# A change to a kernel

A Trainium2 kernel in raw Bass. Each change is traced through the code before it is run; then its result is given, and at the end why.

## The inputs

From the reference program:

~~~python
D_MODEL = 1024
BATCH = 1
SEQ = 512
DEPTH = 2
N_SUB = 3
HALF_STEP = 0.5
D_FF = 2816
CONV_WIDTH = 4
EPS = 1e-6
LRU_WIDTH = D_MODEL
LRU_HEADS = 8
LRU_BLOCK = LRU_WIDTH // LRU_HEADS
LRU_C = 8.0
SSD_WIDTH = D_MODEL
SSD_HEADDIM = 64
SSD_HEADS = SSD_WIDTH // SSD_HEADDIM
SSD_GROUPS = 2
SSD_STATE = 128
SSD_CHUNK = 128
SSD_CONV_DIM = SSD_WIDTH + 2 * SSD_GROUPS * SSD_STATE
HYB_SPLITS = (LRU_WIDTH, 2 * LRU_WIDTH, 2 * LRU_WIDTH + SSD_WIDTH, 2 * LRU_WIDTH + SSD_WIDTH + SSD_CONV_DIM)
HYB_IN = HYB_SPLITS[-1] + SSD_HEADS
HYB_OUT = LRU_WIDTH + SSD_WIDTH
MLSTM_WIDTH = 2 * D_MODEL
MLSTM_HEADS = 4
MLSTM_HEADDIM = MLSTM_WIDTH // MLSTM_HEADS
MLSTM_QKV_BLOCK = 4
MLSTM_CHUNK = 64
N_EVEN = (DEPTH + 1) // 2
N_ODD = DEPTH // 2
DEPTH_2 = 1
HEAD_DIM = 64
ATTN_GROUPS = ((128, 1), (512, 4), (2048, 16))
ATTN_HEADS_PER_GROUP = 4
ATTN_HEADS = ATTN_HEADS_PER_GROUP * len(ATTN_GROUPS)
ATTN_WIDTH = ATTN_HEADS * HEAD_DIM
ATTN_BLOCK = 128
ROPE_THETA = 500000.0
def setup_inputs(seed=0):
    out = dict(first_inputs(seed))
    for name, value in second_inputs(seed + 1).items():
        if name != "x":
            out[name + "_2"] = value
    return out
def setup_inputs(seed=0):
    import zlib
    import numpy as np
    out = dict(_drawn_inputs(seed))
    spreads = {}
    factors = {'lru_ba': 8.0,
     'lru_bx': 8.0,
     'ssd_conv_b': 2.992,
     'ssd_d': 3.202,
     'mlstm_conv_b': 3.139,
     'mlstm_norm_g': 2.741,
     'mlstm_skip': 4.074,
     'norm_mix_post_2': 3.839,
     'norm_ffn_pre_2': 3.513,
     'norm_ffn_post_2': 4.148,
     'iclr_a0_2': 5.989,
     'gn_w_2': 4.386,
     'gn_b_2': 8.0}
    for name, (base, spread) in spreads.items():
        noise = np.random.default_rng([zlib.crc32(name.encode()), seed]).standard_normal(out[name].shape)
        drawn = base * np.exp(spread * noise) if base else spread * noise
        out[name] = __import__('jax').numpy.asarray(drawn.astype(out[name].dtype))
    for name, factor in factors.items():
        out[name] = (out[name] * factor).astype(out[name].dtype)
    return out
~~~

## The kernel

This version passes the check below. Parts that the changes do not touch are left out, as marked.

~~~python
from contextlib import ExitStack, contextmanager, nullcontext
import numpy as np
import concourse.bass as bass
from concourse import mybir
F32 = mybir.dt.float32
F32R = mybir.dt.float32r
I32 = mybir.dt.int32
ALU = mybir.AluOpType
ACT = mybir.ActivationFunctionType
AX_X = mybir.AxisListType.X
P = 128
S = 512
# ... lines 13 to 32 left out
ML_H = 4
MLC = 2 * D // P
HC = MLC // ML_H
# ... lines 36 to 61 left out
        self.sem, self.base = sem, 0
# ... lines 63 to 76 left out
    K.stage_sems = []
# ... lines 78 to 82 left out
    K.stage_sems = None
def open_block(K):
    K.block_scope = K.nc.Block()
    K.block = K.block_scope.__enter__()
def close_block(K):
    K.block_scope.__exit__(None, None, None)
    K.block = None
    if K.retired:
        retire(K, K.retired)
        K.retired = []
# ... lines 93 to 96 left out
def setup(nc, ctx, dram):
    K = Core()
    K.nc, K.dram, K.ctx = nc, dram, ctx
    K.top = [nc.sbuf_base]
# ... lines 101 to 104 left out
        K.top[0] = (K.top[0] + 31) // 32 * 32
# ... lines 106 to 108 left out
    K.at, K.sb = at, sb
    K.stage_sems, K.block, K.retired = None, None, []
    def sem(name):
        if K.stage_sems is None:
            return ctx.enter_context(nc.semaphore(name))
        K.stage_sems.append(nc.alloc_semaphore(name=name))
        return K.stage_sems[-1]
    K.sem = sem
    K.count = lambda name: Count(K.sem(name))
    K.cols_at, ncols = column_map()
    K.x = sb("residual", [P, DC, S])
    K.h_at = (K.top[0] + 31) // 32 * 32
    K.h_hi = sb("h_hi", [P, DC, S], F32R)
    K.h_lo_at = (K.top[0] + 31) // 32 * 32
    K.h_lo = sb("h_lo", [P, DC, S], F32R)
    K.w_raw_at = (K.top[0] + 31) // 32 * 32
    K.w_raw = sb("w_raw", [P, RING, KB_MAX * P])
    K.w_hi_at = (K.top[0] + 31) // 32 * 32
    K.w_hi = sb("w_hi", [P, SPLIT, KB_MAX * P], F32R)
    K.w_lo_at = (K.top[0] + 31) // 32 * 32
    K.w_lo = sb("w_lo", [P, SPLIT, KB_MAX * P], F32R)
    K.cols = sb("cols", [P, ncols])
    K.consts = sb("consts", [P, NCONST])
    K.mods = sb("mods", [P, 192])
    K.gain = sb("gain", [P, DC])
    K.coef = sb("coef", [P, DC])
    K.c_act = sb("c_act", [P, 16])
    K.c_turn = sb("c_turn", [P, ADA_TURNS * DC])
    K.arena = (K.top[0] + 31) // 32 * 32
    K.ident = K.consts[:, 0:P]
    K.ones = K.consts[:, P:2 * P]
    K.causal = K.consts[:, 2 * P:3 * P]
    K.ps = [nc.alloc_psum_tensor(f"bank{i}", [P, S], F32) for i in range(8)]
    K.w_loaded = [K.sem(f"w_loaded{i}") for i in range(RING)]
    K.hi_done = K.count("w_hi_done")
    K.lo_done = K.count("w_lo_done")
    K.tile_mm = K.count("tile_mm")
    K.bank_free = K.count("bank_free")
    K.ada_loaded, K.ada_base = [K.sem(f"ada_loaded{i}") for i in range(2)], 0
    K.ada_step, K.ada_mm, K.ada_out = K.count("ada_step"), K.count("ada_mm"), K.count("ada_out")
    K.sq_done, K.sq_added = K.count("sq_done"), K.count("sq_added")
    K.rms_sum, K.rms_step, K.rms_root, K.rms_row = (K.count("rms_" + n) for n in ("sum", "step", "root", "row"))
    K.scaled, K.h_hi_done, K.h_ready, K.x_written = (K.count(n) for n in ("h_scaled", "h_hi_done", "h_ready", "x_written"))
    K.rs, K.pad4 = sb("rms_rs", [P, NT]), sb("rms_pad", [P, NT])
    K.final_small = [sb(n, [P, NT]) for n in ("final_r", "final_both")]
    K.t = at("h_scaled", [P, DC, S], F32, K.h_lo_at)
    K.arena = (K.top[0] + 31) // 32 * 32
    K.coef_done = K.count("coef_done")
    K.silu_done, K.gu_hi_done, K.gu_lo_done = K.count("silu_done"), K.count("gu_hi_done"), K.count("gu_lo_done")
    K.tile0 = 0
# ... lines 159 to 161 left out
def col(K, name, i=0, n=1):
    a, _ = K.cols_at[name]
    return K.cols[:, a + i:a + i + n]
def load_tile(K, sp, w, kb, t, slot, value):
    if value is not None:
        sp.wait_ge(K.lo_done.sem, value)
    sp.dma_start(K.w_raw[:, slot, 0:kb * P], w[bass.ds(t, 1)].rearrange("o p n -> p (o n)")).then_inc(K.w_loaded[slot], 16)
def split_hi(K, act, kb, slot, half, g):
    act.wait_ge(K.w_loaded[slot], 16 * (g // RING + 1) if isinstance(g, int) else (g + (RING - slot)) * (16 // RING))
    act.wait_ge(K.tile_mm.sem, g + PRIMED - 1)
    K.nc.scalar.activation(K.w_hi[:, half, 0:kb * P], K.w_raw[:, slot, 0:kb * P], ACT.Copy).then_inc(K.hi_done.sem, 1)
def split_lo(K, dve, kb, slot, half, g):
    dve.wait_ge(K.hi_done.sem, g + PRIMED + 1)
    K.nc.vector.tensor_tensor(K.w_lo[:, half, 0:kb * P], K.w_raw[:, slot, 0:kb * P],
                              K.w_hi[:, half, 0:kb * P].bitcast(F32), ALU.subtract).then_inc(K.lo_done.sem, 1)
# ... lines 177 to 187 left out
def gemm(K, w, kb, n_tiles, nxt, mm, pe_wait, act_evac=None, dve_evac=None, turn=4, post=None, side=None, head=None, squares=None, fetched=RING, fetch=RING, aside=None, slots_free=None, dve_first=None):
# ... lines 189 to 193 left out
    with one_block(K) as block:
        @block.sync
        def _(sp):
# ... lines 197 to 206 left out
            def body(i, last):
                for j in range(turn):
# ... lines 209 to 211 left out
                    elif nxt is not None and j - turn + RING < fetch:
# ... lines 213 to 219 left out
        def _(act):
            if head:
                head.act(act, lambda: split_hi(K, act, kb, 1 % RING, 1 % SPLIT, g0 + 1))
            def body(i, last):
                for j in range(turn):
# ... lines 225 to 230 left out
                    elif nxt is not None:
# ... lines 232 to 238 left out
        def _(dve):
# ... lines 240 to 243 left out
            def body(i, last):
                for j in range(turn):
# ... lines 246 to 251 left out
                    elif nxt is not None:
# ... lines 253 to 259 left out
        def _(pe):
            if head:
                head.pe(pe)
            def weights(j, k):
                return K.w_hi[:, j % SPLIT, k * P:(k + 1) * P], K.w_lo[:, j % SPLIT, k * P:(k + 1) * P]
# ... lines 265 to 325 left out
    for c in (K.hi_done, K.lo_done, K.tile_mm):
# ... lines 327 to 331 left out
        self.K, self.group, self.turn = K, group, 0
# ... lines 333 to 349 left out
        K, v = self.K, self.K.nc.vector
# ... lines 351 to 372 left out
        K = self.K
# ... lines 374 to 379 left out
        K = self.K
# ... lines 381 to 385 left out
def first_block(K, first):
# ... lines 387 to 398 left out
    K.sq_added.base = PRIMED
    with nc.Block() as block:
# ... lines 401 to 412 left out
        def _(act):
            act.wait_ge(loaded, 32)
            nc.scalar.activation(K.c_act[:], K.cols[:, K.cols_at["c"][0]:K.cols_at["c"][0] + 16], ACT.Silu).then_inc(silu_done, 1)
            nc.scalar.activation(tiny[:, 4:5], K.consts[:, 0:1], ACT.Copy).then_inc(K.hi_done.sem, PRIMED)
            act.wait_ge(K.tile_mm.sem, PRIMED)
            split_hi(K, act, first[1], 0, 0, 0)
            act.wait_ge(x_loaded, 16)
            for c in range(DC):
                squares.by_act(act, K.x[:, c:c + 1, :], c, c % 2)
        @block.gpsimd
        def _(pool):
            nc.gpsimd.memset(tiny[:, 7:8], 0.0).then_inc(K.sq_added.sem, PRIMED)
            squares.clear(pool)
            for c in range(DC - 1):
                squares.add(pool, c, c % 2)
        @block.vector
        def _(dve):
            v = nc.vector
            v.memset(tiny[:, 0:1], 0.0).then_inc(K.lo_done.sem, PRIMED)
            v.memset(tiny[:, 1:2], 0.0).then_inc(K.tile_mm.sem, PRIMED)
            v.memset(tiny[:, 2:3], 0.0).then_inc(K.bank_free.sem, PRIMED)
            v.memset(tiny[:, 3:4], 0.0).then_inc(K.ada_out.sem, 1)
            for n, c in enumerate((K.prod_done, K.conv_step)):
                v.memset(tiny[:, 5 + n:6 + n], 0.0).then_inc(c.sem, 2 * PRIMED)
            dve.wait_ge(silu_done, 1)
            own = ADA_FIRST - (ADA_GROUPS - ADA_TURNS)
            turns = K.c_turn[:].rearrange("p (t k) -> p t k", k=DC)
            v.tensor_copy(turns[:, 0:own, :], K.c_act[:, None, 0:DC].to_broadcast([P, own, DC]))
            v.tensor_copy(turns[:, own:, :], K.c_act[:, None, DC:2 * DC].to_broadcast([P, ADA_TURNS - own, DC]))
            link = Chain(dve, step)
            for n, g in enumerate(range(ADA_UP_FRONT)):
                dve.wait_ge(ada_loaded[n], 16)
                for k in range(2 * ADA_TILES):
                    block_k = ada[n][:, k // 2, (k % 2) * S:(k % 2 + 1) * S]
                    if k == 0:
                        link(v.tensor_scalar(acc[:, n], block_k, K.c_act[:, k:k + 1], None, ALU.mult))
                    else:
                        link(v.scalar_tensor_tensor(acc[:, n], block_k, K.c_act[:, k:k + 1], acc[:, n], ALU.mult, ALU.add))
            split_lo(K, dve, first[1], 0, 0, 0)
            dve.wait_ge(reduced, n_up)
            for n, g in enumerate(range(ADA_UP_FRONT)):
                a = K.cols_at["ada_b"][0] + 4 * g
                v.tensor_tensor(K.mods[:, 4 * g:4 * g + 4], mod_ps[:, 4 * n:4 * n + 4], K.cols[:, a:a + 4], ALU.add).then_inc(out, 1)
            dve.wait_ge(out, n_up)
        @block.tensor
        def _(pe):
            pe.wait_ge(loaded, 32)
            for n in range(n_up):
                pe.wait_ge(step.sem, 2 * ADA_TILES * (n + 1))
                for m in range(4):
                    last = nc.tensor.matmul(mod_ps[:, 4 * n + m:4 * n + m + 1], acc[:, n, m * P:(m + 1) * P],
                                            K.ones[:, 0:1], start=True, stop=True)
                last.then_inc(reduced, 1)
    for c in (K.hi_done, K.lo_done, K.tile_mm, K.bank_free):
        c.base = PRIMED
    K.ada_out.base = 1
    squares.advance()
    for c in (K.prod_done, K.conv_step):
        c.base = 2 * PRIMED
class Squares:
    def __init__(self, K, name, base, per=2, gain=None):
        self.K, self.per = K, per
        self.gain = K.cols_at[gain][0] if gain else None
        self.n = 2 if gain else 1
        self.sq = [K.at(f"sq_{name}{n}", [P, 2, S], F32, base + 3 * n * S * 4) for n in range(self.n)]
        self.acc = [K.at(f"sq_acc_{name}{n}", [P, S], F32, base + (3 * n + 2) * S * 4) for n in range(self.n)]
    def clear(self, pool):
        for acc in self.acc:
            self.K.nc.gpsimd.memset(acc[:], 0.0).then_inc(self.K.sq_added.sem, 1)
    def by_act(self, act, src, o, slot):
        A = self.K.nc.scalar.activation
        act.wait_ge(self.K.sq_added.sem, self.K.sq_added(self.n * o))
        A(self.sq[0][:, slot:slot + 1, :], src, ACT.Square).then_inc(self.K.sq_done.sem, 1)
        if self.gain is not None:
            A(self.sq[1][:, slot:slot + 1, :], src, ACT.Square, scale=self.K.cols[:, bass.ds(self.gain + o, 1)]).then_inc(self.K.sq_done.sem, 1)
    def by_dve(self, dve, src, o, slot):
        dve.wait_ge(self.K.sq_added.sem, self.K.sq_added(o))
        self.K.nc.vector.tensor_tensor(self.sq[0][:, slot:slot + 1, :], src, src, ALU.mult).then_inc(self.K.sq_done.sem, 1)
    def add(self, pool, o, slot):
        K = self.K
        for n in range(self.n):
            pool.wait_ge(K.sq_done.sem, K.sq_done(self.n * o + n + 1))
            pool.wait_ge(K.sq_added.sem, K.sq_added(self.n * o + n + 1))
            K.nc.gpsimd.tensor_tensor(self.acc[n][:], self.acc[n][:], self.sq[n][:, slot, :], ALU.add).then_inc(K.sq_added.sem, 1)
    def advance(self):
        self.K.sq_done.base += DC * self.n
# ... lines 499 to 507 stand in the diff
        pe.wait_ge(K.sq_added.sem, K.sq_added(0))
        for n, (acc, _) in enumerate(self.parts):
# ... lines 510 to 525 stand in the diff
        K.nc.scalar.activation(K.rs[:], K.ps[self.SUM][:, 0:NT], ACT.Sqrt, bias=col(K, "eps"), scale=1.0 / D).then_inc(K.rms_root.sem, 1)
    def rms_dve(self, dve):
        K, v = self.K, self.K.nc.vector
        dve.wait_ge(K.rms_root.sem, K.rms_root(1))
        v.reciprocal(K.rs[:], K.rs[:]).then_inc(K.rms_step.sem, 1)
    def rms_advance(self):
        K = self.K
        for c in (K.rms_sum, K.rms_step, K.rms_root, K.rms_row):
            c.base += 1
class Modulated(Rms):
    def __init__(self, K, gain, scale, shift):
        super().__init__(K)
        self.gain, self.scale, self.shift = gain, scale, shift
    def pe(self, pe):
        self.rms_pe(pe)
    def act(self, act, second_weights):
        K = self.K
        self.rms_act(act)
        second_weights()
        for c in range(DC):
            act.wait_ge(K.scaled.sem, K.scaled(c + 1))
            K.nc.scalar.activation(K.h_hi[:, c, :], K.t[:, c, :], ACT.Identity, bias=self.shift[:, c:c + 1]).then_inc(K.h_hi_done.sem, 1)
    def dve(self, dve, second_weights):
        K, v = self.K, self.K.nc.vector
        dve.wait_ge(K.bank_free.sem, K.bank_free(0))
        if K.x_written.base:
            dve.wait_ge(K.x_written.sem, K.x_written(0))
        v.scalar_tensor_tensor(K.gain[:], self.scale, 1.0, self.gain, ALU.add, ALU.mult).then_inc(K.x_written.sem, 1)
        self.rms_dve(dve)
        second_weights()
        dve.wait_ge(K.x_written.sem, K.x_written(1))
        dve.wait_ge(K.rms_row.sem, K.rms_row(1))
        for c in range(DC):
            v.scalar_tensor_tensor(K.t[:, c, :], K.x[:, c, :], K.gain[:, c:c + 1], K.ps[self.ROW][:], ALU.mult, ALU.mult).then_inc(K.scaled.sem, 1)
        for c in range(DC):
            dve.wait_ge(K.h_hi_done.sem, K.h_hi_done(c + 1))
            v.scalar_tensor_tensor(K.h_lo[:, c, :], K.t[:, c, :], self.shift[:, c:c + 1], K.h_hi[:, c, :].bitcast(F32),
                                   ALU.add, ALU.subtract).then_inc(K.h_ready.sem, 1)
    def advance(self):
        self.rms_advance()
        self.K.x_written.base += 1
# ... lines 567 to 573 stand in the diff
        self.own_root, self.own_r, self.own_row, self.own_copied, self.own_scaled = (K.sem(f"final_{n}") for n in ("root", "r", "row", "row_copied", "scaled"))
        self.r, self.both = K.final_small
    def pe(self, pe):
        K, mm = self.K, self.K.nc.tensor.matmul
        self.rms_pe(pe)
        for t in range(NT):
            last = mm(K.ps[self.OWN][:, t * P:(t + 1) * P], self.r[:, t:t + 1].to_broadcast([P, P]), K.ident, start=True, stop=True)
        last.then_inc(self.own_row, 1)
    def rms_act(self, act):
        K, A = self.K, self.K.nc.scalar.activation
        act.wait_ge(K.rms_sum.sem, K.rms_sum(1))
        A(self.r[:], K.ps[self.SUM][:, 0:NT], ACT.Sqrt, bias=col(K, "eps"), scale=1.0 / D).then_inc(self.own_root, 1)
        act.wait_ge(self.own_r, 3)
        A(K.rs[:], self.both[:], ACT.Sqrt, bias=col(K, "eps"), scale=1.0 / D).then_inc(K.rms_root.sem, 1)
    def rms_dve(self, dve):
        K, v = self.K, self.K.nc.vector
        dve.wait_ge(K.x_written.sem, K.x_written(1))
        v.tensor_tensor(K.gain[:], K.gain[:], self.final, ALU.mult).then_inc(K.x_written.sem, 1)
        dve.wait_ge(self.own_root, 1)
        v.reciprocal(self.r[:], self.r[:]).then_inc(self.own_r, 1)
        dve.wait_ge(self.own_r, 1)
        v.tensor_tensor(self.both[:], self.r[:], K.ps[self.SUM][:, NT:2 * NT], ALU.mult).then_inc(self.own_r, 1)
        dve.wait_ge(self.own_r, 2)
        v.tensor_tensor(self.both[:], self.both[:], self.r[:], ALU.mult).then_inc(self.own_r, 1)
        dve.wait_ge(K.rms_root.sem, K.rms_root(1))
        v.reciprocal(K.rs[:], K.rs[:]).then_inc(self.own_r, 1)
        dve.wait_ge(self.own_r, 4)
        v.tensor_tensor(K.rs[:], K.rs[:], self.r[:], ALU.mult).then_inc(K.rms_step.sem, 1)
        dve.wait_ge(K.x_written.sem, K.x_written(2))
    def act(self, act, second_weights):
        super().act(act, second_weights)
        act.wait_ge(self.own_row, 1)
        self.K.nc.scalar.activation(self.row[:], self.K.ps[self.OWN][:], ACT.Copy).then_inc(self.own_copied, 1)
    def loads(self, sp):
        pass
    def loads_last(self, sp):
        pass
    def pe_last(self, pe):
        pass
    def act_last(self, act):
        pass
    def pool(self, pool):
        K = self.K
        pool.wait_ge(self.own_copied, 1)
        pool.wait_ge(K.scaled.sem, K.scaled(DC))
        for c in range(DC):
            K.nc.gpsimd.tensor_tensor(K.x[:, c, :], K.x[:, c, :], self.row[:], ALU.mult).then_inc(self.own_scaled, 1)
            pool.wait_ge(self.own_scaled, c + 1)
            K.nc.gpsimd.tensor_scalar(K.x[:, c, :], K.x[:, c, :], self.final[:, c:c + 1], None, ALU.mult)
    def advance(self):
        super().advance()
        self.K.x_written.base += 1
# ... lines 626 to 631 stand in the diff
        def _(pe):
            rms.rms_pe(pe)
        @block.scalar
        def _(act):
            rms.rms_act(act)
            if squares:
                for c in range(DC):
                    act.wait_ge(K.x_written.sem, K.x_written(c + 2))
                    squares.by_act(act, K.x[:, c:c + 1, :], c, c % 2)
        if squares:
            @block.gpsimd
            def _(pool):
                pool.wait_ge(K.rms_row.sem, K.rms_row(1))
                squares.clear(pool)
                for c in range(DC - 1):
                    squares.add(pool, c, c % 2)
        if store:
            @block.sync
            def _(sp):
                for c in range(DC):
                    sp.wait_ge(K.x_written.sem, K.x_written(c + 2))
                    sp.dma_start(K.dram["out"][:, c, :], K.x[:, c, :]).then_inc(store, 16)
                sp.wait_ge(store, 16 * DC)
        @block.vector
        def _(dve):
            v = nc.vector
            v.tensor_tensor(K.gain[:], gain, gate, ALU.mult).then_inc(K.x_written.sem, 1)
            rms.rms_dve(dve)
            dve.wait_ge(K.rms_row.sem, K.rms_row(1))
            dve.wait_ge(K.x_written.sem, K.x_written(1))
            for c in range(DC):
                v.scalar_tensor_tensor(t[:, c, :], src[:, c, :], K.gain[:, c:c + 1], K.ps[rms.ROW][:], ALU.mult, ALU.mult).then_inc(K.scaled.sem, 1)
                dve.wait_ge(K.scaled.sem, K.scaled(c + 1))
                v.tensor_tensor(K.x[:, c, :], K.x[:, c, :], t[:, c, :], ALU.add).then_inc(K.x_written.sem, 1)
    rms.rms_advance()
    K.x_written.base += DC + 1
    K.scaled.base += DC
    if squares:
        squares.advance()
def swiglu(K, name, w_gu, w_down, nxt, head, gate, ada=None, double=False):
    nc = K.nc
    sil_done, guhi_done = K.silu_done, K.gu_hi_done
    gu_hi = K.at(f"{name}_gu_hi", [P, FC, S], F32R, K.arena)
    gu_lo = K.at(f"{name}_gu_lo", [P, FC, S], F32R, K.arena + FC * S * 4)
    sil = K.at(f"{name}_sil_t", [P, 2, S], F32, K.arena + 2 * FC * S * 4)
    prod = K.at(f"{name}_prod_t", [P, 2, S], F32, K.arena + 2 * FC * S * 4 + 2 * S * 4)
    side = Modulation(K, ada, K.arena + 2 * FC * S * 4 + 4 * S * 4) if ada else None
    done = K.prod_done
    def mm(k, j):
        return K.h_hi[:, k, :], K.h_lo[:, k, :], j, k == 0, k == DC - 1
    def pe_wait(pe, i, j, t):
        if j % 2 == 0:
            pe.wait_ge(done.sem, done(2 * i + j // 2 - 1))
    def act_evac(act, i, j, t, mm_done):
        f = 2 * i + j // 2
        if j % 2 == 0:
            act.wait_ge(K.tile_mm.sem, mm_done)
            act.wait_ge(done.sem, done(f - 1))
            nc.scalar.activation(sil[:, j // 2, :], K.ps[j][:], ACT.Silu).then_inc(sil_done.sem, 1)
        else:
            act.wait_ge(done.sem, done(f + 1))
            nc.scalar.activation(gu_hi[:, bass.ds(f, 1), :], prod[:, j // 2:j // 2 + 1, :], ACT.Copy).then_inc(guhi_done.sem, 1)
    def dve_evac(dve, i, j, t, mm_done):
        f = 2 * i + j // 2
        if j % 2 == 1:
            dve.wait_ge(K.tile_mm.sem, mm_done)
            dve.wait_ge(sil_done.sem, sil_done(f + 1))
            nc.vector.tensor_tensor(prod[:, j // 2, :], sil[:, j // 2, :], K.ps[j][:], ALU.mult).then_inc(done.sem, 1)
            dve.wait_ge(guhi_done.sem, guhi_done(f + 1))
            nc.vector.tensor_tensor(gu_lo[:, bass.ds(f, 1), :], prod[:, j // 2:j // 2 + 1, :],
                                    gu_hi[:, bass.ds(f, 1), :].bitcast(F32), ALU.subtract).then_inc(K.gu_lo_done.sem, 1)
    gemm(K, w_gu, DC, 2 * FC, (w_down, KB_MAX), mm, pe_wait, act_evac, dve_evac, side=side, head=head)
    low = K.gu_lo_done(0)
    for c in (done, sil_done, guhi_done, K.gu_lo_done):
        c.base += FC
    def mm2(k, j):
        kc = (j % 2) * KB_MAX + k
        return gu_hi[:, kc, :], gu_lo[:, kc, :], j // 2, kc == 0, kc == FC - 1
    project(K, w_down, KB_MAX, 2, mm2, nxt, gate, 0.5, Squares(K, name, K.h_at, gain="final_g" if double else None), side=side,
            ready=lambda pe, j: pe.wait_ge(K.gu_lo_done.sem, low + FC - 1 + j % 2))
def root_table(K, act):
    K.nc.scalar.activation(K.pad4[:], K.consts[:, 0:NT], ACT.Sqrt)
def project(K, w, kb, tpo, mm, nxt, gate, half, squares, turn=4, side=None, ready=None):
# ... lines 715 to 742 left out
def conv_evacs(K, raw, dst, dst0, o0, weights, bias, n_all, ring=True, lead=CONV - 1):
# ... lines 744 to 769 left out
def stream_out(K, w, n, nxt, act_evac, dve_evac=None, post=None, head=None, squares=None, fetched=RING, fetch=RING, aside=None, slots_free=None, ready=None, bank0=0):
# ... lines 771 to 777 left out
    gemm(K, w, DC, n, nxt, mm, pe_wait, act_evac, dve_evac, post=post, head=head, squares=squares,
         fetched=fetched, fetch=fetch, aside=aside, slots_free=slots_free)
# ... lines 780 to 1045 left out
    ps = [[K.ps[4 * g + n] for n in range(4)] for g in range(SSD_G)]
# ... lines 1047 to 1142 left out
def hybrid_out(K, proj, GATE, nxt, gate):
# ... lines 1144 to 1150 left out
    sq_done, sum_done, r_done, root_done, v_done, hi_done = (K.sem(f"hyb_{k}") for k in ("sq", "sum", "r", "root", "v", "hi"))
# ... lines 1152 to 1154 left out
    with one_block(K) as block:
        @block.scalar
        def _(act):
            for g in range(SSD_G):
                nc.scalar.activation(sq[:, per * g:per * (g + 1), :], proj[:, GATE + DC + per * g:GATE + DC + per * (g + 1), :], ACT.Square).then_inc(sq_done, 1)
            with act.Fori(0, DC) as c:
                nc.scalar.activation(hi[:, bass.ds(c, 1), :], proj[:, bass.ds(GATE + c, 1), :], ACT.Copy).then_inc(hi_done, 1)
# ... lines 1162 to 1164 left out
            with act.Fori(0, DC) as c:
                act.wait_ge(v_done, c + 1)
                nc.scalar.activation(hi[:, bass.ds(DC + c, 1), :], proj[:, bass.ds(GATE + DC + c, 1), :], ACT.Copy).then_inc(hi_done, 1)
# ... lines 1168 to 1170 left out
        def _(pool):
            with pool.Fori(0, DC) as c:
                pool.wait_ge(hi_done, c + 1)
# ... lines 1174 to 1182 left out
        def _(dve):
# ... lines 1184 to 1194 left out
            with dve.Fori(DC, 2 * DC) as c:
                dve.wait_ge(hi_done, c + 1)
# ... lines 1197 to 1206 left out
def mlstm(K, nxt, head, gate):
# ... lines 1208 to 1253 left out
    y_done, hi_done, lo_done = K.count("ml_y"), K.sem("ml_hi_done"), K.sem("ml_lo_done")
    free = K.bank_free
    def act_evac(act, i, j, t, mm_done):
# ... lines 1257 to 1259 left out
        nc.scalar.activation(hi[:, bass.ds(t, 1), :], xm[:, bass.ds(t, 1), ML_LEAD:], ACT.Copy).then_inc(hi_done, 1)
    def dve_evac(dve, i, j, t, mm_done):
# ... lines 1262 to 1264 left out
        dve.wait_ge(hi_done, t + 1)
# ... lines 1266 to 1278 left out
        self.K, self.M, self.silu = K, M, silu
# ... lines 1280 to 1305 left out
        K, M = self.K, self.M
# ... lines 1307 to 1311 left out
        K, M = self.K, self.M
# ... lines 1313 to 1317 left out
def ml_heads(K, M):
# ... lines 1319 to 1354 left out
    with one_block(K) as block:
        @block.tensor
        def _(pe):
# ... lines 1358 to 1399 left out
            def scores(h, parts):
                after(pe, "v", 4 * h + 4)
                for sb in parts:
# ... lines 1403 to 1412 left out
            def sums(h):
# ... lines 1414 to 1416 left out
                for t in range(NT):
                    parts = range(1) if h + 1 < ML_H else range(HC)
                    for c in parts:
                        if h + 1 == ML_H:
                            after(pe, "sq", 4 * h + c + 1)
                        last = mm(RB[:, t:t + 1], sq[:, c, tok(t)], K.ones[:, 0:1], start=c == 0, stop=c == parts[-1])
# ... lines 1423 to 1525 left out
        def _(dve):
# ... lines 1527 to 1567 left out
            def weighted(h, parts):
                for sb in parts:
# ... lines 1570 to 1629 left out
def second_block(K):
# ... lines 1631 to 1655 left out
        stream_out(K, d[w], n_tiles, (d[nxt], DC), ae, de, head=head if n == 0 else None, aside=head if n == 0 else None,
                   fetched=RING if n == 0 else RWKV_FETCH, fetch=RWKV_FETCH)
# ... lines 1658 to 1681 left out
    free, merged, hi_done, lo_done = K.bank_free, K.count("merged"), K.sem("merged_hi"), K.sem("merged_lo")
# ... lines 1683 to 1689 left out
    def act_evac(act, i, j, t, mm_done):
        act.wait_ge(merged.sem, 2 * t + 2)
        nc.scalar.activation(K.h_hi[:, bass.ds(t, 1), :], gates[:, bass.ds(t, 1), :], ACT.Copy).then_inc(hi_done, 1)
    def dve_evac(dve, i, j, t, mm_done):
# ... lines 1694 to 1700 left out
        dve.wait_ge(hi_done, t + 1)
# ... lines 1702 to 1762 left out
    norm(K, "n2f", f, col(K, "ffn_post", 0, 8), gate=gt2, store=K.stored)
# ... lines 1764 to 1780 left out
def attention(K, p1, o_hi, o_lo, base):
# ... lines 1782 to 1947 left out
    order2, ln_done, tr_done, e_done, bc_done, fin, hi_done = (K.count("atw_order"), *(K.sem("atw_" + n) for n in ("ln", "tr", "e", "bc", "fin", "hi")))
    with nc.Block() as block:
        @block.scalar
        def _(act):
# ... lines 1952 to 1954 left out
            for c in range(2):
                act.wait_ge(fin, c + 1)
                nc.scalar.activation(o_hi[:, c, :], o[:, 0, c, :], ACT.Copy).then_inc(hi_done, 1)
# ... lines 1958 to 1969 left out
        def _(dve):
# ... lines 1971 to 1997 left out
            for c in range(2):
                dve.wait_ge(hi_done, c + 1)
# ... lines 2000 to 2641 left out
        K = setup(nc, ctx, dram)
        K.prod_done = K.count("prod_done")
        K.conv_step = K.count("conv_step")
# ... lines 2645 to 2650 left out
        K.stored = K.sem("out_stored")
# ... lines 2652 to 2785 left out
~~~

## The check

Each version is built for the chip and then run in the instruction-level simulator with its race detector on. The run must end, and the outputs must be finite and agree with the reference within bounds. A version can fail by a data race, a semaphore race, a deadlock, NaN or inf, wrong values, a read of memory that it has not written, or a refusal by the build. The simulator fills memory that was never written with NaN and refuses most reads of bytes that still belong to an earlier tile.

## Change 1, to the kernel above

~~~diff
--- before.py
+++ after.py
@@ -499,9 +499,13 @@
         self.K.sq_added.base += DC * self.n
         self.K.sq_parts = [(acc, sq[:, 1, :]) for acc, sq in zip(self.acc, self.sq)]
 class Rms:
-    SUM, ROW = 4, 5
+    SUM, ROW, IDLE = 4, 5, 6
     def __init__(self, K):
-        self.K, self.parts = K, K.sq_parts
+        self.K, self.parts, self.followed = K, K.sq_parts, True
+    def keep_busy(self, n):
+        w = self.K.w_hi[:, 0, :]
+        for _ in range(n if self.followed else 0):
+            self.K.nc.tensor.matmul(self.K.ps[self.IDLE][:], w[:, 0:P], w[:, 0:S], start=True, stop=True)
     def rms_pe(self, pe):
         K, mm = self.K, self.K.nc.tensor.matmul
         total = K.ps[self.SUM]
@@ -510,16 +514,21 @@
             for t in range(NT):
                 a = n * NT + t
                 mm(total[:, a:a + 1], acc[:, t * P:(t + 1) * P], K.ones[:, 0:1], start=a == 0, stop=False, skip_group_check=True)
+        if self.followed:
+            pe.wait_ge(K.hi_done.sem, K.hi_done(1))
+        self.keep_busy(3)
         pe.wait_ge(K.sq_done.sem, K.sq_done(0))
         for n, (_, end) in enumerate(self.parts):
             for t in range(NT):
                 a = n * NT + t
                 last = mm(total[:, a:a + 1], end[:, t * P:(t + 1) * P], K.ones[:, 0:1], start=False, stop=True, skip_group_check=True)
         last.then_inc(K.rms_sum.sem, 1)
+        self.keep_busy(4)
         pe.wait_ge(K.rms_step.sem, K.rms_step(1))
         for t in range(NT):
             last = mm(K.ps[self.ROW][:, t * P:(t + 1) * P], K.rs[:, t:t + 1].to_broadcast([P, P]), K.ident, start=True, stop=True)
         last.then_inc(K.rms_row.sem, 1)
+        self.keep_busy(8)
     def rms_act(self, act):
         K = self.K
         act.wait_ge(K.rms_sum.sem, K.rms_sum(1))
@@ -567,7 +576,7 @@
         for c in (self.K.scaled, self.K.h_hi_done, self.K.h_ready):
             c.base += DC
 class FinalModulated(Modulated):
-    OWN = 6
+    OWN, IDLE = 6, 3
     def __init__(self, K, gain, scale, shift, final, row):
         super().__init__(K, gain, scale, shift)
         self.final, self.row = final, row
@@ -626,6 +635,7 @@
 def norm(K, name, src, gain, gate, squares=None, store=None):
     nc = K.nc
     rms = Rms(K)
+    rms.followed = store is None
     t = K.t
     with one_block(K) as block:
         @block.tensor
~~~

### Trace

1. The diff in order.
 - Hunk 1: `Rms` gains `IDLE = 6`, `self.followed = True` and `keep_busy(n)`. It issues n matmuls reading `K.w_hi[:, 0, :]` (columns 0:128 stationary, 0:512 moving) and writing all of bank IDLE.
 - Hunk 2: `rms_pe` gains a PE wait on `K.hi_done(1)` and three `keep_busy` calls of 3, 4 and 8. The sum is in bank 4 and the row in bank 5.
 - Hunk 3: `FinalModulated` gets `OWN, IDLE = 6, 3`.
 - Hunk 4: `norm` sets `rms.followed = store is None`.

2. Operand legality. `K.w_hi` is `[P, SPLIT, KB_MAX * P]` in F32R. `mm2` uses `(j % 2) * KB_MAX + k`, with the last index FC - 1 = 21, so KB_MAX is 11 and a row of one half has 1408 columns; 0:512 lies inside. Stationary is 128 by 128, moving 128 by 512. The output is `K.ps[6][:]`, `[P, 512]` F32 = 2048 bytes, exactly one bank. The Trainium skill's PSUM page limits a matmul output to one bank of 512 fp32, which this meets. Both operands are F32R in SBUF.

3. Are those 512 columns written before the first read? In `first_block`, ACT adds PRIMED to `hi_done`, then `split_hi(K, act, first[1], 0, 0, 0)` writes half 0 and adds 1. Afterwards `c.base = PRIMED`, so `hi_done(1)` is PRIMED + 1, exactly the value reached. Tile widths visible are DC = 8 blocks (1024 columns) or 11 blocks (1408), both above 512. The data is a finite weight copy.

4. Later gemms. The `nxt` branches in ACT and DVE handle the following gemm's tiles, and the base advances afterward at `for c in (K.hi_done, K.lo_done, K.tile_mm)`. The head's second weight is `split_hi(..., 1 % RING, 1 % SPLIT, g0 + 1)`, so tile g0 is already split into half 0 before the head. The new wait names tile g0. The tail lines are left out, but the head's tile numbering fixes this arrangement.

5. Can the added wait close a cycle? The split of tile g0 waits for its load and for `tile_mm >= g0 + PRIMED - 1`, matmuls of the previous gemm that PE issued before entering `rms_pe`. ACT issues it before `rms_act`, whose wait is `rms_sum(1)`. In a head, the split of g0 + 1 comes after `rms_act`, but PE asks only for g0. So PE does not wait on something ACT issues behind `rms_sum`. In the last norm there may be no following gemm; `followed` is False with `store`, skipping both the wait and the matmuls. The call `norm(K, "n2f", ..., store=K.stored)` is that one.

6. Can half 0 be overwritten while idle matmuls read it? With two halves, the next writer is the split of g0 + 2, which waits `tile_mm.sem >= (g0 + 2) + PRIMED - 1 = g0 + PRIMED + 1`, the completion of tile g0. That matmul is behind every `keep_busy` on PE. The Trainium skill's TensorE page says matmuls start and complete in program order, so the reads of a norm and of the following head both end before the increment. The g0 + 1 split writes half 1. DVE only reads half 0 for the low part. These two reads of half 0 in SBUF need no order between them.

7. Does `hi_done(1)` admit a semaphore race? Its printed increments come from ACT's splits in queue order, and PRIMED from ACT in `first_block`. The wait is for base + 1. A later split of g0 + 1 may raise it to base + 2, but the earlier one has then completed on the same queue, described as strict FIFO. No clear of it is printed; `stage_sems` does not hold it, since `K.hi_done` is made while `stage_sems` is None.

8. Does bank 6 meet another engine? During `Modulated`, DVE reads `K.ps[self.ROW]` (5) and ACT reads `K.ps[self.SUM]` (4). `norm` is the same. The swiglu gemm uses banks j = 0..3 and its project uses j // 2 = 0, 1. `stream_out` has a `bank0` parameter; if a caller with squares and 8 tiles used 4, bank 6 would hold tile 6 of 8 at the end. The first `keep_busy` follows `sq_added(0)`, which covers the adds for c = 0..6 of the previous squares, hence their squares and evacuations. That leaves tile 7, bank 7. The bank of `Modulation` and the project's body are left out; no printed line puts them in 6.

9. SSD uses `K.ps[4 * g + n]`, all eight banks. Its output feeds `hybrid_out` and then the projection whose squares the next head needs, so its reads of bank 6 precede `sq_added(0)` through data. In `ml_heads` the same chain through the projection applies. `first_block` ends its own `nc.Block()` after DVE has waited for `out`, which covers reads of `mod_ps`.

10. `FinalModulated`. ACT reads bank 6 as OWN into `row`, after PE's `own_row`. With IDLE 6 the matmuls would touch the same bank; here they go to 3. Is bank 3 free? The double squares come from a swiglu project, banks 0 and 1. Bank 3 was last read by DVE in the w_gu gemm for the product of j = 3. The project's `ready` waits `low + FC - 1 + j % 2`; at odd j this is low + FC, so PE has seen the last `gu_lo`, which is behind that product on DVE. Bank 3 is closed. Later gemm tile 3 writes it from PE, in order.

11. Accumulation. SUM in bank 4 opens with `start=a == 0` and continues after three idle matmuls. Their `start=True` clears bits of bank 6 or 3 only; the skill states that the zero region is one bank. The group in bank 4 survives. ROW in bank 5 is written between the second and third bursts and is not touched by them.

12. Signal placement. `last.then_inc(K.rms_sum.sem, 1)` and `last.then_inc(K.rms_row.sem, 1)` stay attached to the real matmuls, before the bursts, since `keep_busy` does not rebind `last`. ACT and DVE see the same counts as before. No added instruction increments anything, and no wait is removed.

13. Weighing. The results in bank 6 or 3 are never consumed; the next user must start a fresh group. The riskiest new access is the read of `w_hi` half 0, closed before by `hi_done(1)` and after by the `tile_mm` wait in `split_hi`. The remaining doubt is an unprinted user of bank 6, such as `Modulation`. The forecast is that the version will pass.

Verdict before the run: it passes the check (chance of passing: 80 in 100).

### Result

The version passed the check. It also gave the right result on a Trainium2 chip.

## Why change 1 passed

A near version deadlocked:

~~~text
DeadlockException: Deadlock detected!
simulate(): machine quiescent with 44 timeline(s) still parked — deadlock:
  core 0 I-25698: parked on SemWait { wait: SyncWait { sync_type: semaphore, id: 104, ant_name: Some("w_hi_done"), wait_mode: sem_ge_imm, wait_value: Some(485), wait_reg: None }, receive_overhead_ns: 29 }
  core 0 I-25726: parked on SemWait { wait: SyncWait { sync_type: semaphore, id: 115, ant_name: Some("rms_sum"), wait_mode: sem_ge_imm, wait_value: Some(10), wait_reg: None }, receive_overhead_ns: 8 }
  core 0 I-25730: parked on SemWait { wait: SyncWait { sync_type: semaphore, id: 122, ant_name: Some("x_written"), wait_mode: sem_ge
~~~

From that version to this one:

~~~diff
--- before.py
+++ after.py
@@ -502,8 +502,8 @@
     SUM, ROW, IDLE = 4, 5, 6
     def __init__(self, K):
-        self.K, self.parts = K, K.sq_parts
+        self.K, self.parts, self.followed = K, K.sq_parts, True
     def keep_busy(self, n):
         w = self.K.w_hi[:, 0, :]
-        for _ in range(n):
+        for _ in range(n if self.followed else 0):
             self.K.nc.tensor.matmul(self.K.ps[self.IDLE][:], w[:, 0:P], w[:, 0:S], start=True, stop=True)
     def rms_pe(self, pe):
@@ -515,5 +515,6 @@
                 a = n * NT + t
                 mm(total[:, a:a + 1], acc[:, t * P:(t + 1) * P], K.ones[:, 0:1], start=a == 0, stop=False, skip_group_check=True)
-        pe.wait_ge(K.hi_done.sem, K.hi_done(1))
+        if self.followed:
+            pe.wait_ge(K.hi_done.sem, K.hi_done(1))
         self.keep_busy(3)
         pe.wait_ge(K.sq_done.sem, K.sq_done(0))
@@ -635,4 +636,5 @@
     nc = K.nc
     rms = Rms(K)
+    rms.followed = store is None
     t = K.t
     with one_block(K) as block:
~~~

The place most easily broken is `norm(K, "n2f", f, ..., store=K.stored)`, where no gemm follows. The rule comes from the code and the message: PE may wait for `K.hi_done(1)` only if ACT splits a next tile before its own `rms_sum` wait. In `norm` the ACT body is only `rms.rms_act(act)` and, if given, the squares, so the split must come from an earlier gemm's tail, which exists only when a weight follows.

This version sets `rms.followed = store is None`, and `if self.followed:` skips the wait at the stored norm. `n if self.followed else 0` drops the idle matmuls too.

The near version waited unconditionally. Its run parks on `w_hi_done` at 485, likely PE in that last norm, asking for a split nobody issues. The final SUM matmuls and their `rms_sum` increment stand behind this wait, so the wait for `rms_sum` at 10 parks, likely ACT. The `x_written` wait is likely in the same chain. The message names no engine or cycle. The lines that differ are exactly this guard.

Where a gemm follows, overwriting of half 0 is held back by `act.wait_ge(K.tile_mm.sem, g + PRIMED - 1)`, given two halves, and by PE's program order, which the Trainium skill's TensorE page states.

The trace in hindsight. The forecast was right. Step 5 decided it: it asks whether the split precedes `rms_sum` on ACT and finds the stored norm exempt through `followed`, which is the near version's fault. Steps 4 and 5 rest on left-out gemm tail lines for the early split of g0; step 6 assumes two halves, since SPLIT is not printed. Steps 8, 9 and 10 rest partly on left-out bodies: `Modulation`, `project`, the SSD and mLSTM readers and the `bank0` callers. The simulator pass shows no conflict found on banks 6 and 3 there. The separate chip run gave the right result, but it does not by itself prove every bank order.

To carry over. When a shared helper gains a wait on a semaphore fed by the next stage's prefetch, check every caller, above all the last one, for a producer that issues its increment without depending on what the waiting engine does afterwards.
